# A change to a kernel

A Trainium2 kernel in raw Bass. Each change is traced through the code before it is run; then its result is given, and at the end why.

## The inputs

From the reference program:

~~~python
D_MODEL = 1024
BATCH = 1
SEQ = 256
DEPTH = 1
N_MIXERS = 4
NORM_EPS = 1e-6
NEG_INF = -1e30
F32 = jnp.float32
MOBA_HEADS = 16
MOBA_HEAD_DIM = D_MODEL // MOBA_HEADS
MOBA_BLOCK = 256
MOBA_TOPK = 3
MOBA_Q_CHUNK = 16
RWKV_HEAD_DIM = 64
RWKV_HEADS = D_MODEL // RWKV_HEAD_DIM
RWKV_DECAY_LORA = 64
RWKV_AAA_LORA = 64
RWKV_GATE_LORA = 160
RWKV_GN_EPS = 64e-5
RWKV_N_MIX = 6
SSD_D_INNER = 2 * D_MODEL
SSD_HEAD_DIM = 64
SSD_HEADS = SSD_D_INNER // SSD_HEAD_DIM
SSD_GROUPS = 4
SSD_STATE = 128
SSD_CONV = 4
SSD_CHUNK = 128
SSD_CONV_DIM = SSD_D_INNER + 2 * SSD_GROUPS * SSD_STATE
SSD_IN_DIM = SSD_D_INNER + SSD_CONV_DIM + SSD_HEADS
SSD_NORM_EPS = 1e-5
CONF_KERNEL = 31
CONF_LN_EPS = 1e-5
D_FF = 2816
FFN_CONV = 3
HEAD_DIM = 64
N_SB_HEADS = 8
N_FOX_HEADS = 8
SB_WIDTH = N_SB_HEADS * HEAD_DIM
FOX_WIDTH = N_FOX_HEADS * HEAD_DIM
MIX_WIDTH = SB_WIDTH + FOX_WIDTH
IN_WIDTH = 3 * SB_WIDTH + 3 * FOX_WIDTH + N_FOX_HEADS
BLOCK_Q = 128
N_MOD = 9
EPS = 1e-6
def setup_inputs(seed=0):
    out = dict(first_inputs(seed))
    for name, value in second_inputs(seed + 1).items():
        if name != "x":
            out[name + "_2"] = value
    return out
def setup_inputs(seed=0):
    import zlib
    import numpy as np
    out = dict(_drawn_inputs(seed))
    spreads = {}
    factors = {'norm_mix': 6.647,
     'norm_ffn': 3.605,
     'ffn_conv_b': 6.878,
     'b_mod_2': 3.667,
     'g_ffn1_2': 6.365,
     'g_mix_2': 4.587,
     'g_q_2': 8.0,
     'g_k_2': 8.0,
     'g_ffn2_2': 7.975}
    for name, (base, spread) in spreads.items():
        noise = np.random.default_rng([zlib.crc32(name.encode()), seed]).standard_normal(out[name].shape)
        drawn = base * np.exp(spread * noise) if base else spread * noise
        out[name] = jnp.asarray(drawn.astype(out[name].dtype))
    for name, factor in factors.items():
        out[name] = (out[name] * factor).astype(out[name].dtype)
    return out
~~~

## The kernel

This version passes the check below. Parts that the changes do not touch are left out, as marked.

~~~python
from contextlib import ExitStack
import numpy as np
import concourse.bass as bass
from concourse import mybir
ALU = mybir.AluOpType
ACT = mybir.ActivationFunctionType
F32 = mybir.dt.float32
F32R = mybir.dt.float32r
BF16 = mybir.dt.bfloat16
AX_X = mybir.AxisListType.X
P = 128
S = 256
D = 1024
KD = D // P
FF = 2816
KF = FF // P
C = 256
KS = 8
SA = S + 2
EPS = 1e-6
NEG = -1e30
NCOL = P + 4 * 44 + 8 + 1
VEC = ("norm_mix", "norm_ffn", "norm_final", "g_ffn1_2", "g_mix_2", "g_ffn2_2", "b_mod_2")
VC = {name: 8 * i for i, name in enumerate(VEC)}
# ... lines 25 to 27 left out
SPL = 3
# ... lines 29 to 31 left out
NORM_BANK, T_BANK, O_BANK = 4, 6, 7
NORM_OF = {"qkv1": 0, "up1": 1, "up2": 2, "qkv3": 3, "up4": 4}
FFN_OF = {"up1": 0, "down1": 0, "up2": 1, "down2": 1, "up4": 2, "down4": 2}
NEXT_NORM = {"o1": "up1", "down1": "up2", "down2": "qkv3", "o3": "up4"}
def slab_table(a):
    def slabs_of(tag, w, k_tiles, cols, width=C):
        found = []
        for c0 in cols:
            for k0 in range(0, k_tiles, KS):
                nk = min(KS, k_tiles - k0)
                src = w[k0 * P:(k0 + nk) * P, c0:c0 + width].rearrange("(k p) c -> p k c", p=P)
# ... lines 43 to 46 left out
    def o_slabs(w):
        cut = []
        for lo_k, hi_k in ((0, 6), (6, 8)):
            for c0 in (0, C):
                src = w[lo_k * P:hi_k * P, c0:c0 + C].rearrange("(k p) c -> p k c", p=P)
# ... lines 52 to 55 left out
    phases = [
# ... lines 57 to 59 left out
        ("down1", slabs_of("down", down, KF, allc)),
        ("up2", pairs(("g", "u"), (a["w1_gate_2"][0], a["w1_up_2"][0]), KD, range(0, FF, C))),
        ("down2", slabs_of("down", a["w1_down_2"][0], KF, allc)),
        ("qkv3", slabs_of("f", w_in, KD, [2976], 104)
         + slabs_of("qkv", w_in, KD, [0, 512, 1024, 1536, 2048, 2560, 256, 768, 1280, 1792, 2304, 2816])),
        ("o3", o_slabs(a["w_o_2"][0])),
        ("up4", pairs(("g", "u"), (a["w2_gate_2"][0], a["w2_up_2"][0]), KD, range(0, FF, C))),
        ("down4", slabs_of("down", a["w2_down_2"][0], KF, allc)),
    ]
# ... lines 69 to 75 stand in the diff
    return c0 // P if ph == "qkv1" else QKV3_TILE[c0 // 512 * 512] + (c0 % 512) // P
class Steps:
    def __init__(self):
        self.list, self.place, self.count = [], {}, {}
    def put(self, kind, *key):
        n = self.count.get(kind, 0) + 1
        self.count[kind] = n
        self.place[(kind,) + key] = n
        self.list.append((kind,) + key)
    def nth(self, kind, *key):
        return self.place[(kind,) + key]
class Plan:
    def __init__(self, slabs):
        self.slabs = slabs
        self.st = st = Steps()
        self.chunk_done = {}
        self.groups = []
        self.heads = []
        self.group_of = {}
        self.first_of = {}
        self.w_of = {}
        self.lay()
    def lay(self):
        slabs, st = self.slabs, self.st
# ... lines 100 to 124 left out
        offer(0)
        for n in range(KD):
            st.put("ain", "qkv1", n)
# ... lines 128 to 135 stand in the diff
        fill_through(2)
        st.put("gq")
        pending, waiting, flight, scaling = [], [], [], []
        o_ready, v_ready = set(), set()
        mod = {"u": 0}
        def mod_step():
            u = mod["u"]
# ... lines 143 to 204 left out
        norm = "qkv1"
        deferred = []
        def evict(g):
            ph, tag, c0 = self.groups[g]
# ... lines 209 to 229 left out
            elif tag == "u":
                st.put("evict", g, 0)
                fill(1)
                st.put("evict", g, 1)
                fill(1)
                st.put("evict", g, 4)
            else:
                st.put("evict", g, 0)
                if ph == "down4":
                    for n in (c0 // P, c0 // P + 1):
# ... lines 240 to 250 stand in the diff
            prev = ph
            if ph == "qkv3" and first:
                o_ready.clear()
                v_ready.clear()
            if first and tag in ("o", "down") and ph not in ("o1", "down4"):
                st.put("modul", NEXT_NORM[ph])
            if first and ph in ("down2", "down4", "o3"):
                st.put("hcol", ph)
# ... lines 259 to 304 left out
            if i + 1 < len(slabs) and slabs[i + 1][0] != ph and ph in NEXT_NORM:
                norm = NEXT_NORM[ph]
# ... lines 307 to 312 left out
class Once:
    def __init__(self, eng):
        self.eng, self.seen = eng, {}
    def wait_ge(self, sem, value):
        if value > 0 and self.seen.get(sem.name, 0) < value:
            self.eng.wait_ge(sem, value)
            self.seen[sem.name] = value
def build_program(nc, a, out):
    with ExitStack() as ctx:
        def sb(name, shape, dt=F32):
            return ctx.enter_context(nc.sbuf_tensor(name, shape, dt))
        def sem(name):
            return ctx.enter_context(nc.semaphore(name))
        banks = [ctx.enter_context(nc.psum_tensor(f"bank{i}", [P, 512], F32)) for i in range(8)]
        raw = sb("raw", [P, RAW, KS, C])
        whi = sb("whi", [P, SPL, KS, C], F32R)
        wlo = sb("wlo", [P, SPL, KS, C], F32R)
        XT = sb("XT", [P, KD, S])
        Ahi_flat = sb("Ahi", [P, KD * SA], F32R)
        Alo_flat = sb("Alo", [P, KD * SA], F32R)
        with ExitStack() as scope:
            ca = scope.enter_context(nc.sbuf_tensor("ca", [P, 4, S], F32))
            hb = scope.enter_context(nc.sbuf_tensor("hb", [P, 2, S], F32))
        QKV = sb("QKV", [P, 24, S])
# ... lines 337 to 349 stand in the diff
        identb = sb("identb", [P, P], BF16)
        negb = sb("negb", [P, 2 * P], BF16)
        negs = sb("negs", [P, P], BF16)
        cols = sb("cols", [P, NCOL])
        vec = cols[:, 0:P]
# ... lines 355 to 357 left out
        modT = sb("modT", [P, 72])
        msum = sb("msum", [P, 72])
        gcol = sb("gcol", [P, 8])
# ... lines 361 to 367 stand in the diff
            Hlo = scope.enter_context(nc.sbuf_tensor("Hlo", [P, KF, S], F32R))
        Ohi = sb("Ohi", [P, KD, S], F32R)
        Olo = sb("Olo", [P, KD, S], F32R)
        Vn = sb("Vn", [P, 2, D])
        FA = sb("FA", [P, 4, S], F32R)
# ... lines 373 to 382 left out
        slabs = slab_table(a)
        plan = Plan(slabs)
        st, nth, heads, groups = plan.st, plan.st.nth, plan.heads, plan.groups
        s_x = [sem(f"s_x{q}") for q in range(4)]
        s_first = [sem(f"s_first{q}") for q in range(4)]
        s_raw = [sem(f"s_raw{q}") for q in range(RAW)]
        s_mring = [sem(f"s_mring{q}") for q in range(MR)]
        s_out = [sem(f"s_out{q}") for q in range(4)]
        s_vec, s_rest, s_fmove = sem("s_vec"), sem("s_rest"), sem("s_fmove")
        s_const, s_eps, s_shb0 = sem("s_const"), sem("s_eps"), sem("s_shb0")
        s_whi, s_wlo, s_chunk = sem("s_whi"), sem("s_wlo"), sem("s_chunk")
# ... lines 394 to 401 stand in the diff
        s_cond, s_cact, s_msum, s_mod = sem("s_cond"), sem("s_cact"), sem("s_msum"), sem("s_mod")
        s_scaled = sem("s_scaled")
        s_conv0, s_conv1, s_silu, s_h0, s_h1 = (sem(n) for n in ("s_conv0", "s_conv1", "s_silu", "s_h0", "s_h1"))
        s_hhi, s_hlo = sem("s_hhi"), sem("s_hlo")
        s_scores, s_max, s_exp, s_inv, s_scale = (sem(n) for n in ("s_scores", "s_max", "s_exp", "s_inv", "s_scale"))
        s_stick, s_sp, s_lb = sem("s_stick"), sem("s_sp"), sem("s_lb")
        s_tpe, s_tfree, s_w, s_val, s_ohi, s_olo = (sem(n) for n in ("s_tpe", "s_tfree", "s_w", "s_val", "s_ohi", "s_olo"))
        s_lsum, s_vn = sem("s_lsum"), sem("s_vn")
        s_gq, s_qsq, s_qln, s_qr, s_qkn = (sem(n) for n in ("s_gq", "s_qsq", "s_qln", "s_qr", "s_qkn"))
        s_f1, s_f2, s_f3, s_f4, s_fsplit, s_fset = (sem(n) for n in ("s_f1", "s_f2", "s_f3", "s_f4", "s_fsplit", "s_fset"))
# ... lines 412 to 421 stand in the diff
        mul_g = {g: k + 1 for k, g in enumerate(g for g, x in enumerate(groups) if x[1] in ("g", "u") or x[:2] == ("qkv3", "qkv"))}
        res_g = {g: k + 1 for k, g in enumerate(g for g, x in enumerate(groups) if x[1] in ("o", "down"))}
        last_slab = {g: i for i, g in plan.group_of.items()}
# ... lines 425 to 431 stand in the diff
        def pair_of(g):
            return (0, 1) if g % 2 == 0 else (2, 3)
        def chunk_of_group(g):
            i = last_slab[g]
            return plan.chunk_done[i, slabs[i][4] // 2 - 1]
        def res_group(ph, n):
            return next(g for g, x in enumerate(groups) if x[0] == ph and x[1] in ("o", "down") and x[2] // P in (n, n - 1))
        BEFORE = {"up1": "o1", "up2": "down1", "qkv3": "down2", "up4": "o3"}
# ... lines 440 to 444 left out
        def _(sp):
            need = Once(sp)
            def load(i):
                if i >= len(slabs):
                    return
                nk, width, src = slabs[i][4], slabs[i][6], slabs[i][7]
                if i >= RAW:
                    q = (slabs[i - RAW][4] + 1) // 2 - 1
                    need.wait_ge(s_wlo, nth("lo", i - RAW, q))
                sp.dma_start(raw[:, i % RAW, 0:nk, 0:width], src).then_inc(s_raw[i % RAW], 16)
# ... lines 455 to 484 left out
        def _(pool):
            need = Once(pool)
            made = [0]
            def put(t, value):
                need.wait_ge(s_const, made[0])
                pool.memset(t, value).then_inc(s_const, 1)
                made[0] += 1
            def keep(t, pattern, op, fill, mult):
                need.wait_ge(s_const, made[0])
                pool.affine_select(out=t, in_=t, compare_op=op, fill=fill, base=0, pattern=pattern,
                                   channel_multiplier=mult).then_inc(s_const, 1)
# ... lines 496 to 502 stand in the diff
            keep(negb[:, P:2 * P], [[-1, P]], ALU.is_ge, NEG, 1)
            put(blk[:, :], 0.0)
            put(blk[0:64, 0:64], 1.0)
            put(blk[64:128, 64:128], 1.0)
            put(negf[:, :], -1.0)
            put(upn[:, :], -1.0)
# ... lines 509 to 527 stand in the diff
                pool.wait_ge(s_fsplit, 2)
                for h in range(8):
                    i, r0 = h // 2, 64 * (h % 2)
                    for q in range(2):
# ... lines 532 to 553 stand in the diff
            exp_ln()
            def weights(i, q):
                width, k0, k1 = slabs[i][6], 2 * q, 2 * q + 2
# ... lines 557 to 560 left out
                need.wait_ge(s_chunk, plan.chunk_done.get((i - SPL, q), 0))
                act.activation(whi[:, i % SPL, k0:k1, 0:width], raw[:, i % RAW, k0:k1, 0:width], ACT.Copy).then_inc(s_whi, 1)
            def x_here(ph, n):
                if ph == "qkv1":
                    need.wait_ge(s_x[n // 2], 16)
                    return
                g = res_group(BEFORE[ph], n)
                if n % 2 == 0:
                    need.wait_ge(s_xeven, res_g[g])
                else:
                    need.wait_ge(s_evicted, g + 1)
            def a_in(ph, n):
                x_here(ph, n)
                if ph == "qkv1":
                    need.wait_ge(s_vec, 16)
                    g = vec[:, VC["norm_mix"] + n:VC["norm_mix"] + n + 1]
                else:
# ... lines 578 to 610 stand in the diff
            def shift_hi(ph):
                need.wait_ge(s_shcopy, SHIFTED[ph])
                act.activation(Ahi(ph)[:, :, S:SA], shb[:, :, :], ACT.Copy).then_inc(s_shhi, 1)
            def condition():
                need.wait_ge(s_cond, 16)
                silu()
                act.activation(cact[:, :], cact[:, :], ACT.Silu).then_inc(s_cact, 1)
            def evict(g, part):
                ph, tag, c0 = groups[g]
                bk, j = pair_of(g), c0 // C
                if tag == "f":
# ... lines 622 to 627 left out
                    act.activation(y, y, ACT.Exp, scale=-1.0).then_inc(s_f2, 1)
                    need.wait_ge(s_f2, 2)
                    act.activation(y, y, ACT.Ln, bias=1.0).then_inc(s_f2, 1)
# ... lines 631 to 639 left out
                elif tag in ("cg", "cu"):
                    half, sl = (0, 0) if tag == "cg" else (22, 2)
                    if part == 0:
# ... lines 643 to 645 left out
                        for i in range(2):
                            c = half + 2 * j + i
                            act.activation(ca[:, sl + i, :], banks[bk[i]][:, 0:S], ACT.Identity, bias=cvec[:, 3, c:c + 1],
                                           scale=cvec[:, 2, c:c + 1]).then_inc(s_conv0, 1)
# ... lines 650 to 663 left out
            def hidden_hi(g):
                ph, tag, c0 = groups[g]
# ... lines 666 to 697 left out
            def turned(n):
# ... lines 699 to 702 left out
                act.activation(W8[:, 2 * i + 1, :], banks[T_BANK][:, 0:3 * P], ACT.Copy).then_inc(s_w, 1)
            def later(n):
# ... lines 705 to 707 left out
                act.activation(W8[:, 2 * i + 1, :], W8[:, 2 * i, :], ACT.Exp).then_inc(s_w, 1)
            def values(n):
                kind, ph, h = heads[n]
                if h % 2:
                    need.wait_ge(s_val, n + 1)
                    act.activation(Ohi[:, h // 2, :], banks[O_BANK][:, 0:S], ACT.Copy).then_inc(s_ohi, 1)
            def v_turned(ph, tile):
                need.wait_ge(s_tpe, t_use["vturn", ph, tile] + 1)
                c = (tile - 16) * P
                src = banks[T_BANK][:, 0:2 * S].rearrange("p (a c) -> p a c", a=2)
                act.activation(Vn[:, :, c:c + S], src, ACT.Copy).then_inc(s_vn, 1)
            def qk_norm(base):
                k = nth("qkn", base)
                lb = tmp[:, 2:4, :].rearrange("p a b -> p (a b)")
                exp_ln()
                need.wait_ge(s_eps, 1)
                need.wait_ge(s_tpe, t_use["qkn", base] + 1)
                need.wait_ge(s_qkn, k - 1)
# ... lines 726 to 732 stand in the diff
                if step[0] in part_of:
                    part_of[step[0]](*step[1:])
# ... lines 735 to 741 stand in the diff
                hi, lo = whi[:, i % SPL, k0:k1, 0:width], wlo[:, i % SPL, k0:k1, 0:width]
                need.wait_ge(s_whi, nth("hi", i, q))
                dve.tensor_tensor(lo, raw[:, i % RAW, k0:k1, 0:width], hi.bitcast(F32), ALU.subtract).then_inc(s_wlo, 1)
            def a_in(ph, n):
                g = vec[:, VC["norm_mix"] + n:VC["norm_mix"] + n + 1] if ph == "qkv1" else gcol[:, n:n + 1]
# ... lines 747 to 767 stand in the diff
                need.wait_ge(s_evicted, g + 1)
                if n >= 4:
                    need.wait_ge(s_ahi, 8 + n - 3)
                    need.wait_ge(s_alo, 8 + n - 3)
                f0 = VC["norm_ffn"] + n
                dve.scalar_tensor_tensor(out=tmp[:, n % 4, :], in0=XT[:, n, :], scalar=vec[:, f0:f0 + 1], in1=Rr[:, 0, :],
                                         op0=ALU.mult, op1=ALU.mult).then_inc(s_latey, 1)
            def late_lo(n):
                need.wait_ge(s_ahi, 8 + n + 1)
                dve.tensor_tensor(Alo("up1")[:, n, 0:S], tmp[:, n % 4, :], Ahi("up1")[:, n, 0:S].bitcast(F32), ALU.subtract).then_inc(s_alo, 1)
            def modulate(ph):
# ... lines 779 to 782 left out
                ins = dve.scalar_tensor_tensor(out=gcol[:, :], in0=modT[:, scv:scv + 8], scalar=1.0, in1=vec[:, g0:g0 + 8],
                                               op0=ALU.add, op1=ALU.mult)
                if ph == "up2":
                    ins.then_inc(s_gcol0, 1)
                    need.wait_ge(s_gcol0, 1)
                    f0 = VC["norm_final"]
                    ins = dve.tensor_tensor(gcol[:, :], gcol[:, :], vec[:, f0:f0 + 8], ALU.mult)
                ins.then_inc(s_gcol, 1)
                need.wait_ge(s_shb0, 1)
                dve.tensor_copy(shb[:, :, 0], modT[:, sh:sh + 8]).then_inc(s_shcopy, 1)
                need.wait_ge(s_shhi, k)
                dve.tensor_tensor(Alo(ph)[:, :, S:SA], shb[:, :, :], Ahi(ph)[:, :, S:SA].bitcast(F32), ALU.subtract).then_inc(s_ashift, 1)
            def gates(ph):
# ... lines 796 to 801 stand in the diff
            def mod_dot(u):
                w = mring[:, u % MR, :]
                need.wait_ge(s_mring[u % MR], 16 * (u // MR + 1))
                need.wait_ge(s_cact, 1)
                dve.scalar_tensor_tensor(out=w, in0=w, scalar=1.0, in1=cact[:, :], op0=ALU.mult, op1=ALU.mult,
                                         accum_out=msum[:, u:u + 1]).then_inc(s_msum, 1)
            def mod_out(c):
                bm = VC["b_mod_2"] + 8 * c
                need.wait_ge(s_msum, 8 * c + 8)
# ... lines 811 to 819 stand in the diff
            def evict(g, part):
                ph, tag, c0 = groups[g]
                bk, j = pair_of(g), c0 // C
                if part == 0:
                    need.wait_ge(s_chunk, chunk_of_group(g))
                if tag == "qkv" and ph == "qkv1":
                    have_r(ph)
                    scl = 0.125 if c0 < D else 1.0
                    for i in range(2):
                        ins = dve.scalar_tensor_tensor(out=QKV[:, c0 // P + i, :], in0=banks[bk[i]][:, 0:S], scalar=scl,
                                                       in1=Rr[:, 0, :], op0=ALU.mult, op1=ALU.mult)
                    ins.then_inc(s_evicted, 1)
                elif tag == "qkv":
# ... lines 833 to 835 left out
                    for i in range(2):
                        dve.tensor_tensor(QKV[:, base + i, :], banks[bk[i]][:, 0:S], Rr[:, 0, :], ALU.mult).then_inc(s_scaled, 1)
                    for i in range(2):
                        o = QKV[:, base + i, :]
                        need.wait_ge(s_scaled, 2 * mul_g[g] - 1 + i)
                        ins = dve.tensor_scalar(o, o, banks[bk[i]][:, S:S + 1], scl, ALU.add, ALU.mult)
                    ins.then_inc(s_evicted, 1)
                elif tag == "f":
                    evict_f(g, bk[0])
                elif tag in ("cg", "cu"):
                    half, sl = (0, 0) if tag == "cg" else (22, 2)
                    if part in (1, 2):
                        for i in range(2):
# ... lines 849 to 854 left out
                            ins = dve.scalar_tensor_tensor(
# ... lines 856 to 861 left out
                    elif part == 3 and tag == "cu":
                        need.wait_ge(s_evicted, g + 1)
                        need.wait_ge(s_hlo, 2 * pair_g[g] - 2)
                        for i in range(2):
                            need.wait_ge(s_silu, 2 * silu_g[g - 1] - 1 + i)
                            ins = dve.tensor_tensor(hb[:, i, :], ca[:, 2 + i, :], ca[:, i, :], ALU.mult)
# ... lines 868 to 873 left out
                elif tag == "g":
# ... lines 875 to 878 left out
                    for i in range(2):
                        ins = dve.tensor_copy(bcol[:, i:i + 1], banks[bk[i]][:, S:S + 1])
                    ins.then_inc(s_evicted, 1)
                elif tag == "u":
                    if part == 0:
                        have_r(ph)
                        for i in range(2):
                            dve.tensor_tensor(ca[:, 2 + i, :], banks[bk[i]][:, 0:S], Rr[:, 0, :], ALU.mult).then_inc(s_scaled, 1)
                    elif part == 1:
                        need.wait_ge(s_hlo, 2 * pair_g[g] - 2)
                        for i in range(2):
                            need.wait_ge(s_scaled, 2 * mul_g[g] - 1 + i)
                            need.wait_ge(s_silu, 2 * silu_g[g - 1] - 1 + i)
                            ins = dve.scalar_tensor_tensor(out=hb[:, i, :], in0=ca[:, 2 + i, :], scalar=banks[bk[i]][:, S:S + 1],
                                                           in1=ca[:, i, :], op0=ALU.add, op1=ALU.mult)
                            if i == 0:
                                ins.then_inc(s_h0, 1)
                            else:
                                ins.then_inc(s_evicted, 1)
                    else:
                        hidden_lo(g)
                else:
# ... lines 901 to 903 left out
                    for i in range(2):
                        n = c0 // P + i
                        x, b = XT[:, n, :], banks[bk[i]]
# ... lines 907 to 923 stand in the diff
                            ins = dve.scalar_tensor_tensor(out=x, in0=b[:, 0:S], scalar=hcol[:, n:n + 1], in1=x,
                                                           op0=ALU.mult, op1=ALU.add)
                        if i == 0:
                            ins.then_inc(s_xeven, 1)
                        else:
                            ins.then_inc(s_evicted, 1)
            def hidden_lo(g):
                n = 2 * (groups[g][2] // C)
# ... lines 932 to 934 left out
            def evict_f(g, b):
# ... lines 936 to 938 left out
                dve.tensor_tensor(x, banks[b][p, 0:S], Rr[p, 0, :], ALU.mult).then_inc(s_f1, 1)
                need.wait_ge(s_f1, 1)
                dve.tensor_scalar(x, x, banks[b][p, S:S + 1], None, ALU.add).then_inc(s_f1, 1)
                need.wait_ge(s_f1, 2)
                need.wait_ge(s_rest, 16)
                dve.tensor_scalar(x, x, bfc[p, 0:1], None, ALU.add).then_inc(s_f1, 1)
# ... lines 945 to 947 left out
                dve.tensor_tensor_scan(F, x, x, 0.0, ALU.add, ALU.bypass).then_inc(s_f3, 1)
# ... lines 949 to 963 left out
            def scale(n):
# ... lines 965 to 970 left out
                dve.tensor_scalar(p[:, P:3 * P], p[:, P:3 * P], s[:, 1:2], None, ALU.mult).then_inc(s_scale, 1)
            def stick_sum(n):
# ... lines 973 to 976 left out
                dve.scalar_tensor_tensor(out=spl, in0=z, scalar=0.0, in1=lb, op0=ALU.max, op1=ALU.add).then_inc(s_sp, 1)
                need.wait_ge(s_sp, k)
                dve.scalar_tensor_tensor(out=lb, in0=z, scalar=0.0, in1=lb, op0=ALU.min, op1=ALU.subtract).then_inc(s_lb, 1)
            def later(n):
# ... lines 981 to 983 left out
                dve.tensor_tensor(lb, lb, banks[T_BANK][:, 0:3 * P], ALU.add).then_inc(s_lsum, 1)
            def values(n):
                kind, ph, h = heads[n]
                if h % 2:
                    f = h // 2
                    need.wait_ge(s_ohi, nth("values", n) // 2)
                    dve.tensor_tensor(Olo[:, f, :], banks[O_BANK][:, 0:S], Ohi[:, f, :].bitcast(F32), ALU.subtract).then_inc(s_olo, 1)
            def qk_norm(base):
                need.wait_ge(s_qr, nth("qkn", base))
                need.wait_ge(s_gq, 1)
                for n in (base, base + 1):
                    q = QKV[:, n, :]
                    gi = n - 4 if n < 8 else n - 8
# ... lines 997 to 1004 stand in the diff
                    part_of[step[0]](*step[1:])
        @block.tensor
        def _(pe):
# ... lines 1008 to 1020 left out
            def multiply(i, kt):
                ph, tag, c0, k0, nk, last, width, _ = slabs[i]
                g = plan.group_of[i]
                kg = k0 + kt
                need.wait_ge(s_wlo, nth("lo", i, kt // 2))
                xh, xl, ncol = here(tag, ph, kg)
# ... lines 1027 to 1033 stand in the diff
                    lo = wlo[:, i % SPL, kt, j * P:j * P + m]
                    o = banks[pair_of(g)[j]][0:m, 0:ncol]
                    pe.matmul(o, hi, xh, start=kg == 0, stop=False)
                    pe.matmul(o, hi, xl, start=False, stop=False)
                    ins = pe.matmul(o, lo, xh, start=False, stop=last and kt == nk - 1)
                if kt % 2 == 1:
                    ins.then_inc(s_chunk, 1)
# ... lines 1041 to 1054 stand in the diff
                f, po = h // 2, 64 * (h % 2)
                b = banks[S_BANKS[n % 2]]
                q, k = QKV[po:po + 64, f, :], QKV[po:po + 64, 8 + f, :]
# ... lines 1058 to 1061 left out
                elif n >= 2:
                    need.wait_ge(s_lb, stick[n - 2])
                if kind == "sb":
                    for o0, k0, q0, cut in ((0, 0, 0, True), (P, 0, P, False), (S, P, P, True)):
                        ins = pe.matmul(b[:, o0:o0 + P], k[:, k0:k0 + P], q[:, q0:q0 + P], start=True, stop=not cut)
                        if cut:
                            ins = pe.matmul(b[:, o0:o0 + P], identb[:, :], negs[:, :], start=False, stop=True)
                    ins.then_inc(s_scores, 1)
# ... lines 1070 to 1073 left out
                for o0, q0, nk in ((0, 0, P), (P, P, S)):
# ... lines 1075 to 1078 left out
                    ins = pe.matmul(b[:, o0:o0 + nk], identb[:, :], negb[:, 2 * P - nk:2 * P], start=False, stop=True)
                ins.then_inc(s_scores, 1)
            def turn(n):
# ... lines 1082 to 1084 left out
                for j in range(3):
                    ins = pe.transpose(b[:, j * P:(j + 1) * P], p[:, j * P:(j + 1) * P], identf[:, :])
# ... lines 1087 to 1119 left out
            def v_turn(ph, tile):
# ... lines 1121 to 1124 left out
                for i in range(2):
                    for h in range(2):
                        c = h * S + i * P
                        ins = pe.transpose(b[:, c:c + P], QKV[:, tile + i, h * P:(h + 1) * P], identf[:, :])
# ... lines 1129 to 1134 left out
            part_of = {"mm": multiply, "norm": norm, "scores": scores, "turn": turn, "later": later,
# ... lines 1136 to 1169 left out
~~~

## The check

Each version is built for the chip and then run in the instruction-level simulator with its race detector on. The run must end, and the outputs must be finite and agree with the reference within bounds. A version can fail by a data race, a semaphore race, a deadlock, NaN or inf, wrong values, a read of memory that it has not written, or a refusal by the build. The simulator fills memory that was never written with NaN and refuses most reads of bytes that still belong to an earlier tile.

## Change 1, to the kernel above

~~~diff
--- before.py
+++ after.py
@@ -69,7 +69,8 @@
     return [(ph,) + s for ph, ss in phases for s in ss]
 MOD_STEPS = {
     "qkv1": lambda i: int(i > 2) + int(i in (4, 7, 10)), "o1": lambda i: 1 + int(i == 16), "up1": lambda i: int(i == 30),
-    "down1": lambda i: 2 - i % 2, "up2": lambda i: int(i > 54) * (i % 2 + int(i % 16 == 8)), "down2": lambda i: 2 - i % 2,
+    "down1": lambda i: 2 * int(i < 47), "up2": lambda i: int(i > 56) * (i % 2 + int(i % 8 == 0)),
+    "down2": lambda i: 2 * int(i < 85),
     "qkv3": lambda i: 0, "o3": lambda i: 0, "up4": lambda i: int(i % 2 == 0), "down4": lambda i: 0}
 QKV3_TILE = {0: 0, 512: 8, 1024: 16, 1536: 4, 2048: 12, 2560: 20}
 def qkv_base(ph, c0):
@@ -128,8 +129,7 @@
             if n % 2:
                 fill(1, force=True)
                 lower()
-                for m in (n - 1, n):
-                    st.put("sq", "qkv1", m, 0)
+                st.put("sq", "qkv1", n // 2)
         offer(1)
         fill_through(1)
         offer(2)
@@ -240,11 +240,10 @@
                         st.put("out", n)
                 else:
                     to = NEXT_NORM[ph]
-                    for n in (c0 // P, c0 // P + 1):
-                        if to != "up1":
+                    if to != "up1":
+                        for n in (c0 // P, c0 // P + 1):
                             st.put("ain", to, n)
-                        for j in range(2 if to == "up2" else 1):
-                            st.put("sq", to, n, j)
+                    st.put("sq", to, c0 // C)
         done = 0
         for i, (ph, tag, c0, k0, nk, last, width, _) in enumerate(slabs):
             first = ph != prev
@@ -337,13 +336,11 @@
         mring = sb("mring", [P, MR, 1024])
         cact = sb("cact", [P, D])
         Rr = sb("Rr", [P, 3, S])
-        lnb = sb("lnb", [P, 1, S])
-        acc = sb("acc", [P, 2, S])
-        sq = sb("sq", [P, 3, S])
-        sq_end = Rr[:, 1:3, :]
+        acc = sb("acc", [P, 2, 2, S])
+        sq = sb("sq", [P, 2, S])
         tmp = sb("tmp", [P, 4, S])
         identf = sb("identf", [P, P])
-        onesf = sb("onesf", [P, P])
+        meanf = sb("meanf", [P, P])
         blk = sb("blk", [P, P])
         upn = sb("upn", [P, P])
         negf = sb("negf", [P, P])
@@ -361,7 +358,9 @@
         hcol = sb("hcol", [P, 8])
         shb = sb("shb", [P, 8, 2])
         bcol = sb("bcol", [P, 4])
-        epsc = sb("epsc", [P, 1])
+        epsc = sb("epsc", [P, 2])
+        lnb = sb("lnb", [P, S])
+        fcol = sb("fcol", [P, 8])
         rs = sb("rs", [P, 4, 4])
         with ExitStack() as scope:
             Hhi = scope.enter_context(nc.sbuf_tensor("Hhi", [P, KF, S], F32R))
@@ -394,8 +393,8 @@
         s_evicted = sem("s_evicted")
         s_ahi, s_alo, s_ashift = sem("s_ahi"), sem("s_alo"), sem("s_ashift")
         s_shcopy, s_shhi = sem("s_shcopy"), sem("s_shhi")
-        s_sq, s_sqr, s_acc, s_sums = sem("s_sq"), sem("s_sqr"), sem("s_acc"), sem("s_sums")
-        s_ln, s_rexp, s_r2, s_rr = sem("s_ln"), sem("s_rexp"), sem("s_r2"), sem("s_rr")
+        s_sq, s_acc, s_sums, s_ln, s_root = sem("s_sq"), sem("s_acc"), sem("s_sums"), sem("s_ln"), sem("s_root")
+        s_fcol, s_fcol0 = sem("s_fcol"), sem("s_fcol0")
         s_latey = sem("s_latey")
         s_gcol0, s_gcol, s_hcol = sem("s_gcol0"), sem("s_gcol"), sem("s_hcol")
         s_xeven, s_xscaled = sem("s_xeven"), sem("s_xscaled")
@@ -412,10 +411,9 @@
         t_use = {step: k for k, step in enumerate(s for s in st.list if s[0] in ("turn", "later", "vturn", "qkn"))}
         soft = {n: k + 1 for k, n in enumerate(m for m, h in enumerate(heads) if h[0] != "sb")}
         stick = {n: k + 1 for k, n in enumerate(m for m, h in enumerate(heads) if h[0] == "sb")}
-        sq_index = {s[1:]: k for k, s in enumerate(s for s in st.list if s[0] == "sq" and not (s[1] == "up1" and s[2] >= 6))}
-        acc_end = {}
-        for ph_, n_, j_ in sq_index:
-            acc_end[ph_] = sq_index[ph_, n_, j_] + 1
+        sq_parts = [(s[1], s[2], j) for s in st.list if s[0] == "sq" for j in range(2 if s[1] == "up2" else 1)]
+        sq_index = {part: k + 1 for k, part in enumerate(sq_parts)}
+        acc_index = {part: k + 1 for k, part in enumerate(p for p in sq_parts if p[1] > 0)}
         conv_g = {g: k for k, g in enumerate(g for g, x in enumerate(groups) if x[1] in ("cg", "cu"))}
         silu_g = {g: k + 1 for k, g in enumerate(g for g, x in enumerate(groups) if x[1] in ("cg", "g"))}
         pair_g = {g: k + 1 for k, g in enumerate(g for g, x in enumerate(groups) if x[1] in ("cu", "u"))}
@@ -425,7 +423,7 @@
         qkv_group = {(ph, qkv_base(ph, c0) + j): g for g, (ph, tag, c0) in enumerate(groups) if tag == "qkv" for j in range(2)}
         NORMS = ("qkv1", "up1", "up2", "qkv3", "up4")
         SHIFTED = {"up2": 1, "qkv3": 2, "up4": 3}
-        R_OF = {"qkv1": 1, "up1": 2, "up2": 3, "qkv3": 5, "up4": 6}
+        ROOT_OF = {"qkv1": 1, "up1": 2, "up2": 3, "qkv3": 5, "up4": 6}
         SHIFT_OF = {"up2": (0, 1, "g_ffn1_2"), "qkv3": (3, 4, "g_mix_2"), "up4": (6, 7, "g_ffn2_2")}
         GATE_OF = {"down2": (2, 0.5), "o3": (5, 1.0), "down4": (8, 0.5)}
         HCOL_OF = {"down2": 1, "o3": 2, "down4": 3}
@@ -496,7 +494,7 @@
                 made[0] += 1
             put(identf[:, :], 0.0)
             keep(identf[:, :], [[-1, P]], ALU.not_equal, 1.0, 1)
-            put(onesf[:, :], 1.0)
+            put(meanf[:, :], 1.0 / D)
             put(identb[:, :], 0.0)
             keep(identb[:, :], [[-1, P]], ALU.not_equal, 1.0, 1)
             put(negb[:, :], 0.0)
@@ -509,19 +507,9 @@
             keep(upn[:, :], [[-1, P]], ALU.is_gt, 0.0, 1)
             put(negs[:, :], 0.0)
             keep(negs[:, :], [[1, P]], ALU.is_gt, NEG, -1)
-            def add_squares(ph, n, j):
-                if ph == "up1" and n >= 6:
-                    return
-                k = sq_index[ph, n, j]
-                s, d = sq[:, k % 3, :], acc[:, j, :]
-                need.wait_ge(s_sq, k + 1)
-                if n == 0:
-                    need.wait_ge(s_sums, NORMS.index(ph))
-                    pool.tensor_copy(d, s).then_inc(s_acc, 1)
-                else:
-                    need.wait_ge(s_acc, k)
-                    pool.tensor_tensor(d, d, s, ALU.add).then_inc(s_acc, 1)
             def spread_f():
+                last = plan.first_of["qkv3"] - 1
+                pool.wait_ge(s_chunk, plan.chunk_done[last, slabs[last][4] // 2 - 1])
                 pool.memset(FA[:, :, :].bitcast(F32), 1.0).then_inc(s_fset, 1)
                 pool.memset(FB[:, :, :].bitcast(F32), 1.0).then_inc(s_fset, 1)
                 pool.wait_ge(s_fset, 2)
@@ -532,22 +520,24 @@
                         pool.dma_start(FA[r0 + q:r0 + q + 1, i, :], fr[96 + h:97 + h, q, :]).then_inc(s_fmove, 16)
                         pool.dma_start(FB[r0 + 2 + q:r0 + 3 + q, i, :], fr[96 + h:97 + h, 2 + q, :]).then_inc(s_fmove, 16)
             for step in st.list:
-                if step[0] == "sq":
-                    add_squares(*step[1:])
-                elif step[0] == "evict" and groups[step[1]][1] == "f":
+                if step[0] == "evict" and groups[step[1]][1] == "f":
                     spread_f()
         n_const = 15
         @block.scalar
         def _(act):
             need = Once(act)
             table = [None]
+            ln = [0]
             def exp_ln():
                 if table[0] != "exp_ln":
                     act.add_instruction(mybir.InstLoadActFuncSet(
                         name=nc.get_next_instruction_name(), engine=mybir.EngineType.Activation, act_func_set_id=6))
                     table[0] = "exp_ln"
             def silu():
-                table[0] = "silu"
+                if table[0] != "silu":
+                    act.add_instruction(mybir.InstLoadActFuncSet(
+                        name=nc.get_next_instruction_name(), engine=mybir.EngineType.Activation, act_func_set_id=18))
+                    table[0] = "silu"
             act.dma_start(vec, a["cols"][:, 0:P]).then_inc(s_vec, 16)
             act.dma_start(cols[:, P:NCOL], a["cols"][:, P:NCOL]).then_inc(s_rest, 16)
             act.dma_start(cact[:, :], a["cond"]).then_inc(s_cond, 16)
@@ -578,33 +568,49 @@
                     need.wait_ge(s_gcol, SHIFTED[ph])
                     g = gcol[:, n:n + 1]
                 act.activation(Ahi(ph)[:, n, 0:S], XT[:, n, :], ACT.Copy, scale=g).then_inc(s_ahi, 1)
-            def squares(ph, n, j):
-                x_here(ph, n)
-                if ph == "up1" and n >= 6:
-                    act.activation(sq_end[:, n - 6, :], XT[:, n, :], ACT.Square).then_inc(s_sqr, 1)
-                    return
-                k = sq_index[ph, n, j]
-                need.wait_ge(s_acc, k - 2)
-                if j == 0:
-                    act.activation(sq[:, k % 3, :], XT[:, n, :], ACT.Square).then_inc(s_sq, 1)
+            def squares(ph, q):
+                if q == 0:
+                    exp_ln()
+                x_here(ph, 2 * q)
+                x_here(ph, 2 * q + 1)
+                for j in range(2 if ph == "up2" else 1):
+                    if q == 0:
+                        need.wait_ge(s_sums, NORMS.index(ph))
+                        o = acc[:, j, :, :]
+                    else:
+                        need.wait_ge(s_acc, acc_index[ph, q, j] - 1)
+                        o = sq[:, :, :]
+                    if j == 0:
+                        act.activation(o, XT[:, 2 * q:2 * q + 2, :], ACT.Square).then_inc(s_sq, 1)
+                    else:
+                        need.wait_ge(s_fcol, 1)
+                        act.activation(o[:, 0, :], XT[:, 2 * q, :], ACT.Square, scale=fcol[:, 2 * q:2 * q + 1])
+                        act.activation(o[:, 1, :], XT[:, 2 * q + 1, :], ACT.Square, scale=fcol[:, 2 * q + 1:2 * q + 2]).then_inc(s_sq, 1)
+            def norm_columns():
+                need.wait_ge(s_fcol0, 1)
+                need.wait_ge(s_eps, 2)
+                exp_ln()
+                act.activation(fcol[:, :], fcol[:, :], ACT.Ln, bias=epsc[:, 0:1]).then_inc(s_fcol0, 1)
+                need.wait_ge(s_fcol0, 2)
+                act.activation(fcol[:, :], fcol[:, :], ACT.Exp, scale=0.5).then_inc(s_fcol, 1)
+            def root(o, src, e):
+                need.wait_ge(s_root, ln[0])
+                act.activation(lnb[:, :], src, ACT.Ln, bias=epsc[:, e:e + 1]).then_inc(s_ln, 1)
+                ln[0] += 1
+                need.wait_ge(s_ln, ln[0])
+                act.activation(o, lnb[:, :], ACT.Exp, scale=-0.5).then_inc(s_root, 1)
+            def norm(ph):
+                b = banks[NORM_BANK]
+                exp_ln()
+                need.wait_ge(s_eps, 2)
+                need.wait_ge(s_sums, NORMS.index(ph) + 1)
+                if ph == "up2":
+                    root(Rr[:, 0, :], b[:, S:2 * S], 1)
+                    root(Rr[:, 1, :], b[:, 0:S], 0)
                 else:
-                    f0 = VC["norm_final"] + n
-                    act.activation(sq[:, k % 3, :], XT[:, n, :], ACT.Square, scale=vec[:, f0:f0 + 1]).then_inc(s_sq, 1)
-            def root(dst, src):
-                exp_ln()
-                act.activation(lnb[:, 0, :], src, ACT.Ln, bias=epsc[:, 0:1], scale=1.0 / D).then_inc(s_ln, 1)
-            def norm(ph):
-                need.wait_ge(s_eps, 1)
-                need.wait_ge(s_sums, NORMS.index(ph) + 1)
-                exp_ln()
-                act.activation(lnb[:, 0, :], banks[NORM_BANK][:, 0:S], ACT.Ln, bias=epsc[:, 0:1], scale=1.0 / D).then_inc(s_ln, 1)
-                need.wait_ge(s_ln, R_OF[ph])
-                act.activation(Rr[:, 1 if ph == "up2" else 0, :], lnb[:, 0, :], ACT.Exp, scale=-0.5).then_inc(s_rexp, 1)
-                if ph == "up2":
-                    need.wait_ge(s_r2, 2)
-                    act.activation(lnb[:, 0, :], Rr[:, 2, :], ACT.Ln, bias=epsc[:, 0:1], scale=1.0 / D).then_inc(s_ln, 1)
-                    need.wait_ge(s_ln, R_OF[ph] + 1)
-                    act.activation(Rr[:, 0, :], lnb[:, 0, :], ACT.Exp, scale=-0.5).then_inc(s_rexp, 1)
+                    root(Rr[:, 0, :], b[:, 0:S], 0)
+                if ph in ("up1", "up2", "up4"):
+                    silu()
             def late_hi(n):
                 need.wait_ge(s_latey, n + 1)
                 act.activation(Ahi("up1")[:, n, 0:S], tmp[:, n % 4, :], ACT.Copy).then_inc(s_ahi, 1)
@@ -726,7 +732,7 @@
                 act.activation(lb, banks[T_BANK][:, :], ACT.Ln, bias=epsc[:, 0:1], scale=1.0 / 64).then_inc(s_qln, 1)
                 need.wait_ge(s_qln, k)
                 act.activation(lb, lb, ACT.Exp, scale=-0.5).then_inc(s_qr, 1)
-            part_of = {"hi": weights, "ain": a_in, "sq": squares, "norm": norm, "latey": late_hi, "modul": shift_hi,
+            part_of = {"hi": weights, "ain": a_in, "gq": norm_columns, "sq": squares, "norm": norm, "latey": late_hi, "modul": shift_hi,
                        "ccol": condition, "evict": evict, "scores": first_pass, "turn": turned, "later": later,
                        "values": values, "vturn": v_turned, "qkn": qk_norm}
             for step in st.list:
@@ -735,7 +741,8 @@
         @block.vector
         def _(dve):
             need = Once(dve)
-            dve.memset(epsc[:, :], EPS).then_inc(s_eps, 1)
+            dve.memset(epsc[:, 0:1], EPS).then_inc(s_eps, 1)
+            dve.memset(epsc[:, 1:2], EPS * EPS).then_inc(s_eps, 1)
             dve.memset(shb[:, :, :], 0.0).then_inc(s_shb0, 1)
             def weights(i, q):
                 width, k0, k1 = slabs[i][6], 2 * q, 2 * q + 2
@@ -747,21 +754,19 @@
                 need.wait_ge(s_ahi, 8 * NORM_OF[ph] + n + 1)
                 dve.scalar_tensor_tensor(out=Alo(ph)[:, n, 0:S], in0=XT[:, n, :], scalar=g, in1=Ahi(ph)[:, n, 0:S].bitcast(F32),
                                          op0=ALU.mult, op1=ALU.subtract).then_inc(s_alo, 1)
-            def norm(ph):
-                if ph != "up2":
+            def norm_columns():
+                f0 = VC["norm_final"]
+                need.wait_ge(s_vec, 16)
+                dve.tensor_tensor(fcol[:, :], vec[:, f0:f0 + 8], vec[:, f0:f0 + 8], ALU.mult).then_inc(s_fcol0, 1)
+            def add_squares(ph, q):
+                if q == 0:
                     return
-                b, o = banks[NORM_BANK], Rr[:, 2, :]
-                need.wait_ge(s_rexp, R_OF[ph])
-                dve.tensor_tensor(o, b[:, S:2 * S], Rr[:, 1, :], ALU.mult).then_inc(s_r2, 1)
-                need.wait_ge(s_r2, 1)
-                dve.tensor_tensor(o, o, Rr[:, 1, :], ALU.mult).then_inc(s_r2, 1)
-                need.wait_ge(s_rexp, R_OF[ph] + 1)
-                dve.tensor_tensor(Rr[:, 0, :], Rr[:, 0, :], Rr[:, 1, :], ALU.mult).then_inc(s_rr, 1)
+                for j in range(2 if ph == "up2" else 1):
+                    need.wait_ge(s_sq, sq_index[ph, q, j])
+                    need.wait_ge(s_acc, acc_index[ph, q, j] - 1)
+                    dve.tensor_tensor(acc[:, j, :, :], acc[:, j, :, :], sq[:, :, :], ALU.add).then_inc(s_acc, 1)
             def have_r(ph):
-                if ph == "up2":
-                    need.wait_ge(s_rr, 1)
-                else:
-                    need.wait_ge(s_rexp, R_OF[ph])
+                need.wait_ge(s_root, ROOT_OF[ph])
             def late_y(n):
                 have_r("up1")
                 g = res_group("o1", n)
@@ -796,6 +801,9 @@
                 cs, scl = GATE_OF[ph]
                 need.wait_ge(s_mod, cs + 1)
                 dve.tensor_scalar(hcol[:, :], modT[:, 8 * cs:8 * cs + 8], 1.0, scl, ALU.add, ALU.mult).then_inc(s_hcol, 1)
+            def first_columns():
+                scale_q()
+                norm_columns()
             def scale_q():
                 need.wait_ge(s_rest, 16)
                 dve.tensor_scalar(gqk[:, 0:4], gqk[:, 0:4], 0.125, None, ALU.mult).then_inc(s_gq, 1)
@@ -811,9 +819,9 @@
                 dve.tensor_tensor(modT[:, 8 * c:8 * c + 8], msum[:, 8 * c:8 * c + 8], vec[:, bm:bm + 8], ALU.add).then_inc(s_mod, 1)
             def scale_x(n):
                 g = res_group("down1", n)
-                have_r("up2")
+                need.wait_ge(s_root, ROOT_OF["up2"] + 1)
                 need.wait_ge(s_alo, 16 + n + 1)
-                need.wait_ge(s_acc, acc_end["up2"])
+                need.wait_ge(s_acc, acc_index["up2", 3, 1])
                 f0 = VC["norm_final"] + n
                 dve.scalar_tensor_tensor(out=XT[:, n, :], in0=XT[:, n, :], scalar=vec[:, f0:f0 + 1], in1=Rr[:, 1, :],
                                          op0=ALU.mult, op1=ALU.mult).then_inc(s_xscaled, 1)
@@ -907,17 +915,17 @@
                         if ph == "o1":
                             need.wait_ge(s_x[n // 2], 16)
                             need.wait_ge(s_alo, n + 1)
-                            need.wait_ge(s_acc, acc_end["qkv1"])
+                            need.wait_ge(s_acc, acc_index["qkv1", 3, 0])
                         elif ph == "down1":
                             need.wait_ge(s_latey, n + 1)
                         elif ph == "down2":
                             need.wait_ge(s_xscaled, n + 1)
                         elif ph == "o3":
                             need.wait_ge(s_alo, 24 + n + 1)
-                            need.wait_ge(s_acc, acc_end["qkv3"])
+                            need.wait_ge(s_acc, acc_index["qkv3", 3, 0])
                         else:
                             need.wait_ge(s_alo, 32 + n + 1)
-                            need.wait_ge(s_acc, acc_end["up4"])
+                            need.wait_ge(s_acc, acc_index["up4", 3, 0])
                         if not gate:
                             ins = dve.tensor_tensor(x, b[:, 0:S], x, ALU.add)
                         else:
@@ -997,8 +1005,8 @@
                     ins = dve.scalar_tensor_tensor(out=q, in0=q, scalar=gqk[:, gi:gi + 1], in1=tmp[:, 2 + n % 2, :],
                                                    op0=ALU.mult, op1=ALU.mult)
                 ins.then_inc(s_qkn, 1)
-            part_of = {"lo": weights, "ain": a_in, "norm": norm, "latey": late_y, "latelo": late_lo, "modul": modulate,
-                       "hcol": gates, "gq": scale_q, "mod": mod_dot, "modout": mod_out, "xscale": scale_x, "evict": evict,
+            part_of = {"lo": weights, "ain": a_in, "sq": add_squares, "latey": late_y, "latelo": late_lo, "modul": modulate,
+                       "hcol": gates, "gq": first_columns, "mod": mod_dot, "modout": mod_out, "xscale": scale_x, "evict": evict,
                        "scores": peak, "scale": scale, "stsum": stick_sum, "later": later, "values": values, "qkn": qk_norm}
             for step in st.list:
                 if step[0] in part_of:
@@ -1027,7 +1035,7 @@
                 if kg == 0:
                     need.wait_ge(s_evicted, g - 1)
                 if tag == "down" and i == plan.first_of[ph] and kt == 0:
-                    pe.matmul(banks[NORM_BANK][:, 511:512], onesf[:, :], onesf[:, 0:1], start=True, stop=True)
+                    pe.matmul(banks[NORM_BANK][:, 511:512], meanf[:, :], meanf[:, 0:1], start=True, stop=True)
                 for j in range(1 if tag == "f" else 2):
                     m = 104 if tag == "f" else P
                     hi = whi[:, i % SPL, kt, j * P:j * P + m]
@@ -1041,14 +1049,10 @@
             def norm(ph):
                 b = banks[NORM_BANK]
                 need.wait_ge(s_const, n_const)
-                need.wait_ge(s_acc, acc_end[ph])
-                late = ph == "up1"
                 for j in range(2 if ph == "up2" else 1):
-                    ins = pe.matmul(b[:, j * S:(j + 1) * S], onesf[:, :], acc[:, j, :], start=True, stop=not late)
-                if late:
-                    for k in range(2):
-                        need.wait_ge(s_sqr, k + 1)
-                        ins = pe.matmul(b[:, 0:S], onesf[:, :], sq_end[:, k, :], start=False, stop=k == 1)
+                    need.wait_ge(s_acc, acc_index[ph, 3, j])
+                    for t in range(2):
+                        ins = pe.matmul(b[:, j * S:(j + 1) * S], meanf[:, :], acc[:, j, t, :], start=t == 0, stop=t == 1)
                 ins.then_inc(s_sums, 1)
             def scores(n):
                 kind, ph, h = heads[n]
~~~

### Trace

1. Hunks in order.
 - MOD_STEPS: new counts for down1, up2 and down2.
 - Plan: one "sq" step per pair of XT tiles, in qkv1 and after each residual evict except down4's.
 - Buffers: acc becomes [P,2,2,S], sq [P,2,S], onesf becomes meanf, epsc gets 2 columns, lnb moves, fcol is new, sq_end is gone.
 - Semaphores: s_sqr, s_rexp, s_r2, s_rr go; s_root, s_fcol, s_fcol0 come.
 - Index tables: sq_index is now 1-based; acc_index counts q>0 only; ROOT_OF is new.
 - Pool: add_squares leaves; spread_f gains an s_chunk wait.
 - ACT: silu loads set 18; squares, norm_columns, root and norm are new.
 - DVE: second epsc memset, norm_columns, add_squares, have_r, first_columns, scale_x and the XT write waits.
 - PE: meanf in the dummy matmul and in norm.

2. MOD_STEPS. Are 16, 40, 64 and 72 sums emitted before modulate for up2, qkv3, up4 and the gate for down4? The slab index is global. qkv1 has 12 slabs (0-11). The printed part of `o_slabs` gives four slabs over two columns; with the other two columns at full depth o1 has 6 (12-17), though that tail is left out. Then up1 is 18-39, down1 40-51, up2 52-73, down2 74-85. Counts: qkv1 9+3=12, o1 5 (its two slabs with nk = 2, 14 and 15, give none), up1 1, total 18 (needs 16). down1: 40..46 give 14, total 32. up2: odd 57..73 give 9, and 64 and 72 give 2, total 43 (needs 40). down2: 74..84 give 22, total 65 (needs 64). up4 has 11 even indices, more than the remaining 7. With 6 slabs every deadline holds.

3. Square buffers, first trip, qkv1. q=0: ACT writes acc[:,0,:,:] with no earlier reader (`s_sums` >= 0), s_sq=1. q=1: `need.wait_ge(s_acc, acc_index[ph, q, j] - 1)` is 0, writes sq, s_sq=2. DVE add waits s_sq >= 2, which is after the acc write on ACT's FIFO, then s_acc=1. q=2 on ACT waits s_acc >= 1, so sq is no longer being read. q=3 waits 2; the add gives s_acc=3. PE waits acc_index["qkv1",3,0]=3.

4. Middle trip, up2. After qkv1 and up1, s_sq=8 and s_acc=6. q=0 waits s_sums >= 2, so PE has read acc for up1; j=0 and j=1 fill acc[:,0] and acc[:,1], s_sq=10. q=1, j=0 waits s_acc >= 6 and writes sq; the DVE add brings 7; j=1 waits 7 before overwriting sq. Only the second j=1 activation increments; the Trainium skill's PSUM page states that ScalarE queues are strict FIFO, so the increment on the second one covers the first. At q=3, acc_index is 11 and 12, and PE waits each before its j.

5. Could ACT and DVE wait on each other? ACT's j=1 square waits DVE's j=0 add, and DVE's add waits only s_sq and its own earlier add. Both engines follow st.list, where evict, ain and sq come in that order. ACT's x_here needs s_evicted, given by the DVE evict before. No cycle.

6. XT overwrite. Is a square still reading when the evict writes? o1 waits s_acc >= 3, the last qkv1 add. down1 waits s_latey, and late_y waits s_root 2, which follows s_sums over all up1 squares. scale_x waits acc_index["up2",3,1]=12, after every up2 square. o3 and up4's successor wait their own q=3 index. Closed.

7. PE norm. Does the second up2 group damage the first? For j=0, t=0 starts and t=1 stops in columns 0:256; only then does j=1 start in 256:512. first_mm clears bits, not data, and the first group is complete. meanf is 1/1024, exact, and n_const stays 15 because one put replaces one put. Earlier ACT reads of bank 4 precede the next squares on ACT, and those feed s_acc, which PE waits for.

8. The dummy matmul writes column 511 at the first down slab. For down2, ACT's second root reads bank 4 after s_root 3, while DVE evicts wait only ROOT_OF=3. Can PE write during that read? PE waits s_evicted for up2 groups; those need s_silu from ACT activations issued after the second root, whose Exp itself waited s_ln. Closed.

9. Arithmetic of the double norm. Before: R0 = R1/sqrt(R1²·mean(f²x²)+eps), which equals 1/sqrt(mean(f²x²)+eps·mean(x²)+eps²), that is 1/sqrt(mean((f²+eps)x²)+eps²). fcol is exp(0.5·ln(f²+eps)); Square with scale fcol gives (f²+eps)x²; epsc column 1 is EPS². `root(Rr[:, 0, :], b[:, S:2 * S], 1)` matches. Rr[:,1] is the plain root, and scale_x waits root 4. Root numbers 1, 2, 3/4, 5, 6 agree with ROOT_OF.

10. lnb and Rr reuse. root waits s_root >= ln[0] before Ln overwrites lnb, and Exp waits s_ln. Rr[:,0] is rewritten after s_sums, which follows the residual evicts and so the earlier DVE reads. Rr[:,1] is written once.

11. fcol: DVE writes f², s_fcol0=1; ACT waits 1 and s_eps 2, Ln in place, s_fcol0=2, waits 2, Exp, s_fcol=1. Two engines increment s_fcol0; can a wait be met by the wrong one? ACT's increment comes after its own wait for DVE's, so 1 can only be DVE's. Both use step "gq" and vec is waited with s_vec.

12. spread_f. FA lies in memory where Hhi/Hlo were. The pool no longer waits on squares, so what keeps the memset off H? `last = plan.first_of["qkv3"] - 1` is the last down2 slab with nk=6, so chunk index 2, its final chunk. PE has then read all of H, and H's writers came before those reads. The later s_fset and s_fsplit waits stay.

13. Activation tables. silu loads once when the flag differs; squares q=0, norm and norm_columns call exp_ln before Ln or Exp. norm's silu precedes only the gate phases. The Trainium skill says a function missing from the active set gives wrong results without fault; it does not say what set 18 holds. Nothing printed contradicts it.

14. Space: acc +2048, sq -1024, fcol +32, epsc +4, about 1 KiB per partition; RAW and MR are left out, so no total can be formed. Operands are legal: DVE adds in SBUF, ACT reads PSUM, Pool touches none.

15. No traced place fails. The riskiest new access is the pool memset of FA over H, closed by the s_chunk wait on down2's last chunk; next is the mod count at o3, 65 against 64. Remaining doubt is set 18, hidden lines and the space total. The forecast is a pass.

Verdict before the run: it passes the check (chance of passing: 80 in 100).

### Result

The version passed the check.

## Why change 1 passed

A near version failed with a data race:

~~~text
RaceCondition: Single-core race (core 0)
WRITE(Hlo) without proper synchronization with prior op WRITE(FA) which is Pool instruction #21, but this WRITE is only synchronized with Pool instructions through #20.
Prior Instruction I-534 :  PL Memset out=[dt.float32@FA_set:[[1024, 128], [1, 1024]]] mode=Const constant=1065353216  update:S[s_fset]++1
Current Instruction I-3047 : DVE TensorTensor wait:S[s_hhi]>=3 out=[dt.float32r@Hlo_set+512:[[5632, 128], [1, 256]]] in=[dt.float32@hb_set:[[512, 128], [1, 256]], dt.float32@Hhi_set+512:[[5632, 128], [1, 256]]] op=AluOpType.subtract  update:S[s_hlo]++1
~~~

From that version to this one:

~~~diff
--- before.py
+++ after.py
@@ -70,6 +70,6 @@
 MOD_STEPS = {
     "qkv1": lambda i: int(i > 2) + int(i in (4, 7, 10)), "o1": lambda i: 1 + int(i == 16), "up1": lambda i: int(i == 30),
-    "down1": lambda i: 2 * int(i < 47), "up2": lambda i: int(i > 56) * (i % 2 + int(i % 16 == 8)),
-    "down2": lambda i: 2 * int(i < 83),
+    "down1": lambda i: 2 * int(i < 47), "up2": lambda i: int(i > 56) * (i % 2 + int(i % 8 == 0)),
+    "down2": lambda i: 2 * int(i < 85),
     "qkv3": lambda i: 0, "o3": lambda i: 0, "up4": lambda i: int(i % 2 == 0), "down4": lambda i: 0}
 QKV3_TILE = {0: 0, 512: 8, 1024: 16, 1536: 4, 2048: 12, 2560: 20}
@@ -509,4 +509,6 @@
             keep(negs[:, :], [[1, P]], ALU.is_gt, NEG, -1)
             def spread_f():
+                last = plan.first_of["qkv3"] - 1
+                pool.wait_ge(s_chunk, plan.chunk_done[last, slabs[last][4] // 2 - 1])
                 pool.memset(FA[:, :, :].bitcast(F32), 1.0).then_inc(s_fset, 1)
                 pool.memset(FB[:, :, :].bitcast(F32), 1.0).then_inc(s_fset, 1)
@@ -593,4 +595,5 @@
                 act.activation(fcol[:, :], fcol[:, :], ACT.Exp, scale=0.5).then_inc(s_fcol, 1)
             def root(o, src, e):
+                need.wait_ge(s_root, ln[0])
                 act.activation(lnb[:, :], src, ACT.Ln, bias=epsc[:, e:e + 1]).then_inc(s_ln, 1)
                 ln[0] += 1
~~~

The place most exposed was `pool.memset(FA[:, :, :].bitcast(F32), 1.0)`. FA reuses memory of the scoped Hhi/Hlo. The change takes `add_squares` off the Pool queue, and with it the waits on `s_sq`, `s_sums` and `s_acc` that used to keep Pool in step with the plan. After that, the loop over `st.list` leaves Pool with only the "f" evict to act on, so its next work after the constants is that memset.

The near version has no wait there. Its message names the Pool write to FA (I-534) and the DVE write to Hlo (I-3047, `wait:S[s_hhi]>=3`, offset 512, so tile 2), synchronised with Pool only through #20. The memset could run while H was still being filled.

In this version `pool.wait_ge(s_chunk, plan.chunk_done[last, slabs[last][4] // 2 - 1])` takes the last slab before qkv3, down2's last, with nk = 6 and chunk index 2. PE has then made its last use of Hhi and Hlo before up4 fills them again, and those matmuls follow the H writes up to then. The rule comes from the message: overlapping writes by two engines must be synchronized. The other two differing hunks do not concern these two accesses; whether they would fail alone is not run.

The trace in hindsight. The forecast was right. Step 12 decided it: it asked what keeps the memset off H once Pool no longer follows the squares, and closed it with the same s_chunk wait that the near version lacks. Recounted: sums 18, 32, 43, 65 in step 2; s_sq 10 and s_acc 7, 11, 12 in step 4; nk = 6 and chunk 2 in step 12; +1060 bytes in step 14.

Step 2 rested on the left-out tail of `o_slabs`, step 13 on what set 18 holds, step 14 on an unseen total. Steps 3 and 4 took ACT's FIFO as completion order, which the Trainium skill states only for the queue. The pass shows that none of these made the check fail; it does not settle set 18 or ACT's order for the chip.

To carry over. When a change moves work off an engine's queue, list the waits that leave with it, and check what then holds back that engine's next write into memory reused from an earlier buffer.
